# A change to a kernel

A Trainium2 kernel in Tile for eight cores. Each change is traced through the code before it is run; then its result is given, and at the end why.

## The inputs

From the reference program:

~~~python
D_MODEL = 1024
BATCH = 1
SEQ = 2048
DEPTH = 1
ATTN_HEADS = 16
ATTN_KV_HEADS = 4
HEAD_DIM = 64
ATTN_WIDTH = ATTN_HEADS * HEAD_DIM
KV_WIDTH = ATTN_KV_HEADS * HEAD_DIM
WINDOW = 128
BLOCK = 128
REL_BUCKETS = 32
REL_MAX_DIST = 128
SSM_EXPAND = 2
SSM_WIDTH = SSM_EXPAND * D_MODEL
SSM_HEAD_DIM = 64
SSM_HEADS = SSM_WIDTH // SSM_HEAD_DIM
SSM_GROUPS = 4
SSM_HEADS_PER_GROUP = SSM_HEADS // SSM_GROUPS
SSM_STATE = 128
CONV_WIDTH = 4
CHUNK = 128
XBC_WIDTH = SSM_WIDTH + 2 * SSM_GROUPS * SSM_STATE
DT_MIN = 0.001
DT_MAX = 0.1
N_BRANCH = 2
IN_WIDTH = ATTN_WIDTH + 2 * KV_WIDTH + ATTN_WIDTH + SSM_WIDTH + XBC_WIDTH + SSM_HEADS + N_BRANCH * D_MODEL
EPS = 1e-6
kernel_name = "hybrid_swa_sink_ssd_gated_merge"
_drawn_inputs = setup_float32
def setup_float32(seed: int = 0) -> dict:
    key = jax.random.key(0)
    ks = jax.random.split(key, 20)
    nrm = jax.random.normal
    L, D = DEPTH, D_MODEL
    dt0 = jnp.exp(jax.random.uniform(ks[12], (L, SSM_HEADS)) * (math.log(DT_MAX) - math.log(DT_MIN)) + math.log(DT_MIN))
    return {
        "x": nrm(ks[0], (BATCH, SEQ, D), jnp.float32),
        "c": nrm(ks[1], (BATCH, D), jnp.float32),
        "w_ada": nrm(ks[2], (L, D, 3 * D)) * (0.5 * D ** -0.5),
        "b_ada": 0.01 * nrm(ks[3], (L, 3 * D)),
        "norm_w": 1 + 0.02 * nrm(ks[4], (L, D)),
        "w_in": nrm(ks[5], (L, D, IN_WIDTH)) * D ** -0.5,
        "q_norm_w": 1 + 0.02 * nrm(ks[6], (L, HEAD_DIM)),
        "k_norm_w": 1 + 0.02 * nrm(ks[7], (L, HEAD_DIM)),
        "rel_bias": 0.5 * nrm(ks[8], (REL_BUCKETS, ATTN_HEADS)),
        "sinks": 0.5 * nrm(ks[9], (L, ATTN_HEADS)),
        "conv_w": nrm(ks[10], (L, CONV_WIDTH, XBC_WIDTH)) * CONV_WIDTH ** -0.5,
        "conv_b": 0.01 * nrm(ks[11], (L, XBC_WIDTH)),
        "dt_bias": dt0 + jnp.log(-jnp.expm1(-dt0)),
        "a_log": jnp.log(jax.random.uniform(ks[13], (L, SSM_HEADS), minval=1.0, maxval=16.0)),
        "d_skip": 1 + 0.1 * nrm(ks[14], (L, SSM_HEADS)),
        "ssm_norm_w": 1 + 0.02 * nrm(ks[15], (L, SSM_WIDTH)),
        "w_attn_proj": nrm(ks[16], (L, ATTN_WIDTH, D)) * ATTN_WIDTH ** -0.5,
        "w_ssm_proj": nrm(ks[17], (L, SSM_WIDTH, D)) * SSM_WIDTH ** -0.5,
        "w_out": nrm(ks[18], (L, D, D)) * D ** -0.5,
    }
def setup_float32(seed=0):
    import zlib
    import numpy as np
    out = dict(_drawn_inputs(seed))
    spreads = {}
    factors = {'b_ada': 8.0,
     'norm_w': 8.0,
     'q_norm_w': 8.0,
     'k_norm_w': 8.0,
     'rel_bias': 7.942,
     'sinks': 200.0,
     'conv_b': 64.0,
     'd_skip': 200.0,
     'ssm_norm_w': 200.0}
    for name, (base, spread) in spreads.items():
        noise = np.random.default_rng([zlib.crc32(name.encode()), seed]).standard_normal(out[name].shape)
        drawn = base * np.exp(spread * noise) if base else spread * noise
        out[name] = __import__('jax').numpy.asarray(drawn.astype(out[name].dtype))
    for name, factor in factors.items():
        out[name] = (out[name] * factor).astype(out[name].dtype)
    return out
def setup_inputs():
    return {k: jnp.asarray(v).astype(jnp.bfloat16) for k, v in setup_float32(0).items()}
~~~

## The kernel

This version passes the check below.

~~~python
import math
import numpy as np
import ml_dtypes
from concourse import mybir
import concourse.bass as bass
from concourse.masks import make_identity
from concourse.kernels.custom_comms.mesh import tile_mesh_allgather_device, tile_mesh_alltoall_device
F32 = mybir.dt.float32
BF = mybir.dt.bfloat16
AF = mybir.ActivationFunctionType
ALU = mybir.AluOpType
AX = mybir.AxisListType
EPS = 1e-6
GROUPS = [list(range(8))]
NEG = -1e30
C_Q, C_K, C_ZA, C_ZM, C_XBC, C_DT, C_G = 0, 1024, 1536, 2560, 4608, 7680, 7712
def input_shard_spec():
    ax = ("core_a", "core_b", "hbm")
    return {"w_ada": (None, None, ax), "b_ada": (None, ax)}
def _bucket(n):
    if n < 16:
        return n
    v = 16 + int(math.log(n / 16) / math.log(8.0) * 16)
    return min(v, 31)
from concourse.libnrt import PhysicalAddress, get_dma_mask_from_physical, logical_to_physical_core_id
def _ninc(arm):
    base = arm.logical - arm.logical % 8
    ph = [logical_to_physical_core_id(base + r, arm.node_id_4, trn_type="TRN2") for r in range(8)]
    return sum(bin(get_dma_mask_from_physical(p_, ph[0])).count("1") for p_ in ph)
def kernel(tc, ins, outs):
    nc = tc.nc
    V, S, T, G = nc.vector, nc.scalar, nc.tensor, nc.gpsimd
    ins = {k_: (v_[:, :, :] if len(v_.shape) == 3 else v_[:, :] if len(v_.shape) == 2 else v_[:]) for k_, v_ in ins.items()}
    x = ins["x"]
    w_in = ins["w_in"].rearrange("l (k p) n -> p (l k) n", p=128)
    w_at = ins["w_attn_proj"].rearrange("l (k p) n -> p (l k) n", p=128)
    w_ss = ins["w_ssm_proj"].rearrange("l (k p) n -> p (l k) n", p=128)
    w_ou = ins["w_out"].rearrange("l (k p) n -> p (l k) n", p=128)
    w_ada = ins["w_ada"].rearrange("l (k p) n -> p (l k) n", p=128)
    oh = np.zeros((128, 384), np.float32)
    for u in range(383):
        d = 255 - u
        if 0 <= d < 128:
            oh[_bucket(d), u] = 1.0
        else:
            oh[32, u] = NEG
    tri = np.triu(np.ones((128, 128), np.float32))
    bi = np.minimum(np.arange(128), np.where(np.arange(128) < 110, 128, 110 + (np.arange(128) - 110) // 2))
    cL = np.zeros((128, 128), np.float32)
    cR = np.zeros((128, 512), np.float32)
    cL[0:2] = 1.0
    for r in range(8):
        cR[2 + r, (r // 2) * 128:(r // 2 + 1) * 128] = 1.0
    for r in range(118):
        cL[10 + r] = -NEG * (bi > r)
        cR[10 + r] = np.tile(bi == r, 4)
    blk = np.kron(np.eye(2), np.ones((64, 64))) / 64.0
    eye = np.eye(128)
    cpk_np = np.concatenate([eye, eye[::-1], blk, tri, cL, oh, cR], axis=1)
    cpk_d = nc.inline_tensor(np.ascontiguousarray(cpk_np).astype(ml_dtypes.bfloat16), name="cpk_c")
    flag = np.ones((8, 128), np.float32)
    flag[0] = 0.0
    flag_d = nc.inline_tensor(flag, name="flag_c")
    bias_d = nc.dram_tensor("bias_scr", [16, 384], BF)
    ab_d = nc.dram_tensor("ab_scr", [2, 64, 256], BF)
    wait_d = nc.dram_tensor("wait_scr", [128, 3], F32)
    from contextlib import ExitStack
    with ExitStack() as es:
        es.enter_context(tc.manual_schedule(engines={nc.tensor.engine, nc.scalar.engine, nc.vector.engine, nc.sync.engine}))
        P = es.enter_context(tc.sbuf_pool(name="pers", bufs=1))
        R = es.enter_context(tc.sbuf_pool(name="ring", bufs=8))
        PS = es.enter_context(tc.psum_pool(name="ps", bufs=1))
        es1 = ExitStack()
        E1 = es1.enter_context(tc.sbuf_pool(name="ph1", bufs=1))
        def ps(tag, bufs, shape=(128, 512), dt=F32):
            return PS.tile(list(shape), dt, name=tag, tag=tag, bufs=bufs)
        def gps():
            return ps("g", 3)
        def tps():
            return ps("t", 2, (128, 1024), BF)
        S.preload_act_table_set("natural_log_exp_and_others")
        rowsC = P.tile([8, 128], BF, name="rowsC")
        nc.sync.dma_start(out=rowsC[:], in_=ins["c"].rearrange("b (k p) -> (b k) p", p=128))
        cpk = P.tile([128, 1536], BF, name="cpk")
        nc.scalar.dma_start(out=cpk[:, 0:128], in_=cpk_d[:, 0:128])
        wada = R.tile([128, 8, 384], BF, name="wada", tag="wch")
        nc.sync.dma_start(out=wada[:], in_=w_ada)
        pid = nc.sync.partition_id()
        xt = P.tile([128, 2, 1024], BF, name="xt")
        for t in range(2):
            nc.sync.dma_start(out=xt[:, t, :], in_=x[0, bass.ds(pid * 256 + t * 128, 128), :])
        xnh = R.tile([128, 4, 1024], BF, name="xnh", tag="wch")
        xh = xnh[:, 3, :]
        nc.sync.dma_start(out=xh, in_=x[0, bass.ds((pid * 256 + 1920) % 2048, 128), :])
        fl = P.tile([128, 1], F32, name="fl")
        nc.sync.dma_start(out=fl[:], in_=flag_d[bass.ds(pid, 1), :].rearrange("a p -> p a"))
        nc.sync.dma_start(out=cpk[:, 128:1536], in_=cpk_d[:, 128:1536])
        rowsB = P.tile([35, 128], BF, name="rowsB")
        nc.scalar.dma_start(out=rowsB[0:3, :], in_=ins["b_ada"].rearrange("b (k p) -> (b k) p", p=128))
        nc.scalar.dma_start(out=rowsB[3:11, :], in_=ins["norm_w"].rearrange("b (k p) -> (b k) p", p=128))
        nc.scalar.dma_start(out=rowsB[11:35, :], in_=ins["conv_b"].rearrange("b (k p) -> (b k) p", p=128))
        relb = E1.tile([33, 16], BF, name="relb")
        V.memset(relb[:], 1.0)
        G.dma_start(out=relb[0:32, :], in_=ins["rel_bias"])
        rowsA = E1.tile([98, 128], BF, name="rowsA")
        G.dma_start(out=rowsA[0:96, :], in_=ins["conv_w"].rearrange("l t (c p) -> (l t c) p", p=128))
        for r_, nm_ in ((96, "q_norm_w"), (97, "k_norm_w")):
            G.dma_start(out=rowsA[r_:r_ + 1, :].rearrange("p (a d) -> p a d", a=2), in_=ins[nm_].unsqueeze(1).to_broadcast([1, 2, 64]))
        def bcast_row(pool, name, ap, n):
            t = pool.tile([128, n], BF, name=name)
            G.dma_start(out=t[:], in_=(ap if len(ap.shape) == 2 else ap.unsqueeze(0)).to_broadcast([128, n]))
            return t
        dtb = bcast_row(P, "dtb", ins["dt_bias"], 32)
        alog = bcast_row(P, "alog", ins["a_log"], 32)
        snk = bcast_row(P, "snk", ins["sinks"], 16)
        dsk = bcast_row(P, "dsk", ins["d_skip"], 32)
        ident, flip, blk1, triB, cLt = (cpk[:, i * 128:(i + 1) * 128] for i in range(5))
        oht = cpk[0:33, 640:1024]
        cRt = cpk[:, 1024:1536]
        onesr = P.tile([1, 128], BF, name="onesr")
        V.memset(onesr[:], 1.0)
        ones32 = P.tile([128, 128], F32, name="ones32")
        V.memset(ones32[:], 1.0)
        epst = P.tile([128, 1], F32, name="epst")
        V.memset(epst[:], EPS)
        LT = P.tile([128, 16, 128], BF, name="LT", tag="LT", bufs=1)
        vx = E1.tile([128, 3, 4, 65], BF, name="vx")
        V.memset(vx[:], 1.0)
        def wcols(c):
            return w_in[:, :, c:c + 512]
        WL = [("kv", wcols(C_K)), ("q0", wcols(C_Q)), ("q1", wcols(C_Q + 512)), ("rr0", None), ("rr1", None)]
        zc = {"z%d" % c: wcols(C_ZM + c * 512 if c < 4 else C_ZA + (c - 4) * 512 if c < 6 else C_G + (c - 6) * 512) for c in range(10)}
        for nm_ in ("x4", "z6", "x5", "z7", "x0", "z8", "x1", "x2", "z9", "x3", "z4", "z5", "z0", "z1", "z2", "z3"):
            WL.append((nm_, zc[nm_] if nm_[0] == "z" else wcols(C_XBC + int(nm_[1]) * 512)))
        WL += [("a%d" % n, w_at[:, :, n * 512:(n + 1) * 512]) for n in range(2)]
        WL += [("s%d%d" % (kh, n), w_ss[:, kh * 8:(kh + 1) * 8, n * 512:(n + 1) * 512]) for n in range(2) for kh in range(2)]
        WL += [("o%d" % n, w_ou[:, :, n * 512:(n + 1) * 512]) for n in range(2)]
        W = {}
        wpos = [0]
        def ld(n=1):
            for _ in range(n):
                if wpos[0] >= len(WL):
                    return
                nm_, src_ = WL[wpos[0]]
                wpos[0] += 1
                if src_ is None:
                    W[nm_] = R.tile([128, 8, 512], BF, name="rr", tag="wch")
                    G.tensor_copy(W[nm_][:], cRt.unsqueeze(1).to_broadcast([128, 8, 512]))
                else:
                    W[nm_] = R.tile([128, 8, 512], BF, name="wch", tag="wch")
                    nc.sync.dma_start(out=W[nm_][:], in_=src_)
        pC = ps("s", 2, (128, 1024), BF)
        T.transpose(pC[:, 0:8], rowsC[:], ident[0:8, 0:8])
        cT = P.tile([128, 8], F32, name="cT")
        V.tensor_copy(cT[:], pC[:, 0:8])
        ce = P.tile([128, 8], F32, name="ce")
        S.activation(ce[:], cT[:], AF.Exp, scale=-1.0)
        V.tensor_scalar(ce[:], ce[:], 1.0, None, op0=ALU.add)
        V.reciprocal(ce[:], ce[:])
        cs = P.tile([128, 8], BF, name="cs")
        V.tensor_tensor(cs[:], ce[:], cT[:], op=ALU.mult)
        pB = ps("s", 2, (128, 1024), BF)
        T.transpose(pB[:, 0:35], rowsB[:], ident[0:35, 0:35])
        colB = P.tile([128, 35], F32, name="colB")
        V.tensor_copy(colB[:, 0:11], pB[:, 0:11])
        V.tensor_scalar(colB[:, 11:35], pB[:, 11:35], 0.5, None, op0=ALU.mult)
        mps = ps("v", 1)
        for j in range(3):
            for k in range(8):
                T.matmul(mps[:, j:j + 1], wada[:, k, j * 128:(j + 1) * 128], cs[:, k:k + 1], start=(k == 0), stop=(k == 7))
        mymod = P.tile([128, 3], F32, name="mymod")
        V.tensor_tensor(mymod[:], mps[:, 0:3], colB[:, 0:3], op=ALU.add)
        modT = P.tile([128, 8, 3], F32, name="modT")
        tile_mesh_allgather_device(tc, modT[:], mymod[:], "R p f -> S p R f", replica_groups=GROUPS)
        modc = modT[:].rearrange("p r f -> p (r f)")
        hT = P.tile([128, 8, 384], BF, name="hT")
        xall = [xt[:, 0, :], xt[:, 1, :], xh]
        ssx = P.tile([128, 3], F32, name="ssx")
        rsx = P.tile([128, 3], F32, name="rsx")
        S.activation(hT[:, 0:4, 0:256], xall[0].rearrange("p (a b) -> p a b", a=4), AF.Square, accum_out=ssx[:, 0:1])
        V.scalar_tensor_tensor(hT[:, 4:8, 0:256], xall[1].rearrange("p (a b) -> p a b", a=4), 1.0, xall[1].rearrange("p (a b) -> p a b", a=4), op0=ALU.mult, op1=ALU.mult, accum_out=ssx[:, 1:2])
        tpx = [tps(), tps(), ps("g", 3, (128, 1024), BF), ps("g", 3, (128, 1024), BF)]
        def xnorm(t):
            S.activation(rsx[:, t:t + 1], ssx[:, t:t + 1], AF.Ln, scale=1.0 / 1024, bias=epst[:])
            S.activation(rsx[:, t:t + 1], rsx[:, t:t + 1], AF.Exp, scale=-0.5)
            V.tensor_scalar(xnh[:, t, :], xall[t], rsx[:, t:t + 1], None, op0=ALU.mult)
        def xtr(t):
            for k in range(8):
                T.transpose(tpx[k // 4][:, (k % 4) * 256 + t * 128:(k % 4) * 256 + t * 128 + 128], xnh[:, t, k * 128:(k + 1) * 128], ident)
        xnorm(0)
        xtr(0)
        xnorm(1)
        S.activation(hT[:, 0:4, 0:256], xall[2].rearrange("p (a b) -> p a b", a=4), AF.Square, accum_out=ssx[:, 2:3])
        xtr(1)
        xnorm(2)
        for k in range(8):
            T.transpose(tpx[2 + k // 4][:, (k % 4) * 128:(k % 4 + 1) * 128], xnh[:, 2, k * 128:(k + 1) * 128], ident)
        wdt = P.tile([128, 8, 32], BF, name="wdt")
        nc.sync.dma_start(out=wdt[:], in_=w_in[:, :, C_DT:C_DT + 32])
        nc.sync.dma_start(out=wait_d[:, :], in_=mymod[:])
        ld(2)
        G.tensor_copy(LT[:], cLt.unsqueeze(1).to_broadcast([128, 16, 128]))
        g1 = P.tile([128, 8], F32, name="g1")
        V.scalar_tensor_tensor(g1[:], modc[:, 8:16], 1.0, colB[:, 3:11], op0=ALU.add, op1=ALU.mult)
        for kk in range(4):
            V.tensor_scalar(hT[:, kk, 128:384], tpx[0][:, kk * 256:kk * 256 + 256], g1[:, kk:kk + 1], modc[:, kk:kk + 1], op0=ALU.mult, op1=ALU.add)
            k = 4 + kk
            S.activation(hT[:, k, 128:384], tpx[1][:, kk * 256:kk * 256 + 256], AF.Identity, scale=g1[:, k:k + 1], bias=modc[:, k:k + 1])
        g1f = P.tile([128, 8], F32, name="g1f")
        V.tensor_scalar(g1f[:], g1[:], fl[:], None, op0=ALU.mult)
        sh1f = P.tile([128, 8], F32, name="sh1f")
        V.tensor_scalar(sh1f[:], modc[:, 0:8], fl[:], None, op0=ALU.mult)
        for kk in range(4):
            V.tensor_scalar(hT[:, kk, 0:128], tpx[2][:, kk * 128:(kk + 1) * 128], g1f[:, kk:kk + 1], sh1f[:, kk:kk + 1], op0=ALU.mult, op1=ALU.add)
            k = 4 + kk
            S.activation(hT[:, k, 0:128], tpx[3][:, kk * 128:(kk + 1) * 128], AF.Identity, scale=g1f[:, k:k + 1], bias=sh1f[:, k:k + 1])
        dps = ps("v", 1)
        for t in range(2):
            for k in range(8):
                T.matmul(dps[:, t * 32:t * 32 + 32], hT[:, k, 128 + t * 128:256 + t * 128], wdt[:, k, :], start=(k == 0), stop=(k == 7))
        bp = ps("s", 2)
        T.matmul(bp[0:16, 0:384], relb[:], oht, start=True, stop=True)
        bsm = E1.tile([16, 384], BF, name="bsm")
        V.tensor_copy(bsm[:], bp[0:16, 0:384])
        nc.scalar.dma_start(out=bias_d[:, :], in_=bsm[:])
        pA = ps("s", 2, (128, 1024), BF)
        T.transpose(pA[:, 0:98], rowsA[:], ident[0:98, 0:98])
        cw = P.tile([128, 98], F32, name="cw")
        V.tensor_scalar(cw[:, 0:96], pA[:, 0:96], 0.5, None, op0=ALU.mult)
        V.tensor_copy(cw[:, 96:98], pA[:, 96:98])
        wq8 = P.tile([128, 1], F32, name="wq8")
        V.tensor_scalar(wq8[:], cw[:, 96:97], 0.125, None, op0=ALU.mult)
        wk1 = cw[:, 97:98]
        fneg = P.tile([128, 1], F32, name="fneg")
        V.tensor_scalar(fneg[:], fl[:], 1.0, -NEG, op0=ALU.subtract, op1=ALU.mult)
        biasb = P.tile([128, 16, 256], BF, name="biasb", tag="bx", bufs=1)
        nc.sync.dma_start(out=biasb[:], in_=bass.AP(bias_d[:, :].tensor, 0, [[1, 128], [384, 16], [1, 256]]))
        ld(3)
        def sm(name, dt=F32, n=2):
            return P.tile([128, n, 32], dt, name=name)
        zdt, nzd, dt_, dtA, lnd = sm("zdt"), sm("nzd"), sm("dt_"), sm("dtA"), sm("lnd")
        Ac, tot, Ab, eA = sm("Ac"), sm("tot"), sm("Ab"), sm("eA", BF)
        w2, w2b = sm("w2", F32, 3), sm("w2b", BF, 3)
        dec0 = P.tile([128, 32], BF, name="dec0")
        tsum = P.tile([128, 32], F32, name="tsum")
        dect = P.tile([128, 32], F32, name="dect")
        eA1d = P.tile([128, 32], BF, name="eA1d")
        mine = P.tile([128, 8, 264], BF, name="mine")
        ea = P.tile([128, 32], F32, name="ea")
        ABs = E1.tile([64, 4, 128], BF, name="ABs")
        fl2 = lambda a: a[:].rearrange("p t h -> p (t h)")
        def dt1():
            V.tensor_tensor(zdt[:], dps[:, 0:64].rearrange("p (t h) -> p t h", t=2), dtb[:].unsqueeze(1).to_broadcast([128, 2, 32]), op=ALU.add)
            V.tensor_scalar(nzd[:], zdt[:], -1.0, None, op0=ALU.mult)
            V.tensor_tensor(nzd[:], nzd[:], zdt[:], op=ALU.min)
            S.activation(ea[:], alog[:], AF.Exp)
            S.activation(nzd[:], nzd[:], AF.Exp)
            S.activation(nzd[:], nzd[:], AF.Ln, bias=1.0)
            V.scalar_tensor_tensor(dt_[:], zdt[:], 0.0, nzd[:], op0=ALU.max, op1=ALU.add)
            V.tensor_tensor(dtA[:], dt_[:], ea[:].unsqueeze(1).to_broadcast([128, 2, 32]), op=ALU.mult)
            V.tensor_scalar(dtA[:], dtA[:], 60.0, None, op0=ALU.min)
            V.tensor_scalar(lnd[:], dt_[:], 1e-19, None, op0=ALU.max)
            S.activation(lnd[:], lnd[:], AF.Ln)
        def dt2():
            cps = ps("v", 1)
            T.matmul(cps[:, 0:64], triT[:], fl2(dtA), start=True, stop=True)
            T.matmul(cps[:, 64:128], ones32[:], fl2(dtA), start=True, stop=True)
            T.matmul(cps[0:64, 128:256], fl2(dtA), triT[:], start=True, stop=True)
            T.matmul(cps[0:64, 256:384], fl2(dtA), triT[:], start=True, stop=False)
            T.matmul(cps[0:64, 256:384], fl2(lnd), identf[:], start=False, stop=True)
            V.tensor_copy(ABs[:, 0, :], cps[0:64, 128:256])
            V.tensor_tensor(ABs[:, 1, :], cps[0:64, 128:256], ABs[:, 0, :], op=ALU.subtract)
            V.tensor_scalar(ABs[:, 2, :], cps[0:64, 256:384], -1.0, None, op0=ALU.mult)
            V.scalar_tensor_tensor(ABs[:, 3, :], cps[0:64, 256:384], -1.0, ABs[:, 2, :], op0=ALU.mult, op1=ALU.subtract)
            nc.scalar.dma_start(out=ab_d[:, :, :].rearrange("a h l -> h a l"), in_=ABs[:].rearrange("h (a s) l -> h a (s l)", a=2))
            V.tensor_copy(fl2(Ac), cps[:, 0:64])
            V.tensor_copy(fl2(tot), cps[:, 64:128])
        def dt3():
            V.tensor_tensor(Ab[:], Ac[:], lnd[:], op=ALU.add)
            V.tensor_tensor(w2[:, 0:2, :], Ab[:], tot[:], op=ALU.subtract)
            V.tensor_tensor(w2[:, 2, :], w2[:, 0, :], tot[:, 1, :], op=ALU.subtract)
            V.tensor_tensor(tsum[:], tot[:, 0, :], tot[:, 1, :], op=ALU.add)
            S.activation(eA[:], Ac[:], AF.Exp, scale=-1.0)
            S.activation(w2b[:], w2[:], AF.Exp)
            S.activation(dec0[:], tot[:, 0, :], AF.Exp, scale=-1.0)
            S.activation(dect[:], tsum[:], AF.Exp, scale=-1.0)
            abt = ab_d[:, :, :].tensor
            for t in range(2):
                nc.sync.dma_start(out=W["rr%d" % t][0:2], in_=bass.AP(abt, t * 32 * 256, [[128, 2], [256, 32], [1, 128]]))
            nc.sync.dma_start(out=LT[2:10], in_=bass.AP(abt, 64 * 256, [[128, 8], [1024, 16], [1, 128]]))
            ld(3)
            for j in range(8):
                V.tensor_copy(mine[:, j, 256:264].bitcast(F32), dect[:, j * 4:(j + 1) * 4])
            V.tensor_tensor(eA1d[:], eA[:, 1, :], dec0[:], op=ALU.mult)
        kT = E1.tile([128, 2, 384], BF, name="kT")
        qT = E1.tile([128, 8, 256], BF, name="qT")
        bias0 = E1.tile([128, 16, 128], BF, name="bias0")
        pend = []
        def norm1(pt_, n):
            sq = E1.tile([128, 512], BF, name="sq", bufs=2)
            S.activation(sq[:, 0:n], pt_[:, 0:n], AF.Square)
            return sq
        def norm2(pt_, n, wcol, dst, sq):
            mp = ps("v", 1)
            T.matmul(mp[:, 0:n], blk1, sq[:, 0:n], start=True, stop=True)
            rl = E1.tile([128, 512], F32, name="rl", bufs=1)
            S.activation(rl[:, 0:n], mp[:, 0:n], AF.Ln, bias=epst[:])
            S.activation(rl[:, 0:n], rl[:, 0:n], AF.Exp, scale=-0.5)
            V.scalar_tensor_tensor(dst, pt_[:, 0:n], wcol, rl[:, 0:n], op0=ALU.mult, op1=ALU.mult)
        def flush():
            while pend:
                norm2(*pend.pop(0))
        def vgroup(t):
            vp = gps()
            for k in range(8):
                T.matmul(vp[:, 0:256], hT[:, k, t * 128:(t + 1) * 128], W["kv"][:, k, 256:512], start=(k == 0), stop=(k == 7))
            V.tensor_copy(vx[:, t, :, 0:64], vp[:, 0:256].rearrange("p (h d) -> p h d", h=4))
        vgroup(1)
        dt1()
        triT = P.tile([128, 128], F32, name="triT")
        V.tensor_copy(triT[:], triB)
        identf = P.tile([128, 128], F32, name="identf")
        V.tensor_copy(identf[:], ident)
        vgroup(2)
        vgroup(0)
        for i in range(2):
            kp = gps()
            for k in range(8):
                T.matmul(kp[:, 0:384], W["kv"][:, k, i * 128:(i + 1) * 128], hT[:, k, :], start=(k == 0), stop=(k == 7))
            sq = norm1(kp, 384)
            if i == 0:
                dt2()
            flush()
            pend.append((kp, 384, wk1, kT[:, i, :], sq))
        dt3()
        ld()
        for i in range(2):
            wqv = W["q%d" % i][:].rearrange("p k (two c) -> p k two c", two=2)
            for jj in range(2):
                qp = gps() if (i, jj) == (1, 0) else ps("s", 2)
                for j2 in range(2):
                    j = jj * 2 + j2
                    for k in range(8):
                        for two in range(2):
                            T.matmul(qp[two * 64:two * 64 + 64, j2 * 256:(j2 + 1) * 256], wqv[:, k, two, j * 64:(j + 1) * 64], hT[:, k, 128:384], start=(k == 0), stop=(k == 7))
                sq = norm1(qp, 512)
                flush()
                if i == 0 and jj == 1:
                    V.tensor_scalar(bias0[:], biasb[:, :, 0:128], fneg[:], None, op0=ALU.add)
                pend.append((qp, 512, wq8[:], qT[:, i * 4 + jj * 2:i * 4 + jj * 2 + 2, :].rearrange("p a b -> p (a b)"), sq))
            ld()
        Ee = P.tile([128, 2, 32, 128], BF, name="Ee")
        epend = []
        def estep(t, hg):
            bcp = ps("t", 2)
            T.matmul(bcp[:], LT[:, t * 8 + hg, :], W["rr%d" % t][:, hg, :], start=True, stop=True)
            epend.append((t, hg, bcp))
            if hg == 7:
                ld()
        def eexp():
            while epend:
                t, hg, bcp = epend.pop(0)
                ev_ = Ee[:, t, hg * 4:hg * 4 + 4, :].rearrange("p a b -> p (a b)")
                S.activation(ev_, bcp[:], AF.Exp, scale=-1.0)
        ya = P.tile([128, 2, 16, 64], BF, name="ya")
        units = [(b, i, j2) for b in range(2) for i in range(2) for j2 in range(2)]
        ust = [dict() for _ in units]
        def at1(u):
            b, i, j2 = units[u]
            st = ust[u]
            sp = [ps("s", 2), ps("s", 2)]
            hb = [8 * i + 2 * j2, 8 * i + 4 + 2 * j2]
            for lh in range(2):
                if b == 0:
                    spv = sp[lh][:].rearrange("p (a b) -> p a b", a=2)
                    T.matmul(spv[:, :, 0:128], flip, bias0[:, hb[lh]:hb[lh] + 2, :], start=True, stop=False)
                    T.matmul(spv[:, :, 128:256], flip, biasb[:, hb[lh]:hb[lh] + 2, 128:256], start=False, stop=False)
                else:
                    T.matmul(sp[lh][:], flip, biasb[:, hb[lh]:hb[lh] + 2, :].rearrange("p a b -> p (a b)"), start=True, stop=False)
            for e in range(2):
                for lh in range(2):
                    T.matmul(sp[lh][:, e * 256:(e + 1) * 256], qT[lh * 64:lh * 64 + 64, i * 4 + 2 * j2 + e, b * 128:(b + 1) * 128],
                             kT[lh * 64:lh * 64 + 64, i, b * 128:b * 128 + 256], start=False, stop=(e == 1))
            mx = E1.tile([128, 2, 2], F32, name="mx", bufs=3)
            for lh in range(2):
                V.reduce_max(mx[:, lh, :], sp[lh][:].rearrange("p (a b) -> p a b", a=2), axis=AX.X)
            snkv = snk[:].rearrange("p (i lh j e) -> p i lh j e", i=2, lh=2, j=2)[:, i, :, j2, :]
            V.tensor_tensor(mx[:], mx[:], snkv, op=ALU.max)
            nm = E1.tile([128, 2, 2], F32, name="nm", bufs=3)
            V.tensor_scalar(nm[:], mx[:], -1.0, None, op0=ALU.mult)
            es_ = E1.tile([128, 2, 2], F32, name="es_", bufs=4)
            V.tensor_tensor(es_[:], nm[:], snkv, op=ALU.add)
            st.update(es_=es_, hb=hb, sp=sp, nm=nm)
        def at1x(u):
            st = ust[u]
            sp, nm, es_ = st["sp"], st["nm"], st["es_"]
            pr = E1.tile([128, 4, 256], BF, name="pr", bufs=2)
            for lh in range(2):
                for e in range(2):
                    S.activation(pr[:, lh * 2 + e, :], sp[lh][:, e * 256:(e + 1) * 256], AF.Exp, bias=nm[:, lh, e:e + 1])
            S.activation(es_[:], es_[:], AF.Exp)
            st["pr"] = pr
        def at2(u):
            st = ust[u]
            ptp = tps()
            for hh in range(4):
                for c in range(2):
                    T.transpose(ptp[:, (hh * 2 + c) * 128:(hh * 2 + c + 1) * 128], st["pr"][:, hh, c * 128:(c + 1) * 128], ident)
            pt = E1.tile([128, 8, 128], BF, name="pt", bufs=2)
            V.tensor_copy(pt[:].rearrange("p a b -> p (a b)"), ptp[:])
            st["pt"] = pt
        def at3(u):
            b, i, j2 = units[u]
            st = ust[u]
            pv = ps("v", 1)
            for hh in range(4):
                kvh = 2 * i + hh // 2
                for c in range(2):
                    T.matmul(pv[:, hh * 65:(hh + 1) * 65], st["pt"][:, hh * 2 + c, :], vx[:, b + c, kvh, :], start=(c == 0), stop=(c == 1))
            pvv = pv[:, 0:260].rearrange("p (a b) -> p a b", a=4)
            dn = E1.tile([128, 4], F32, name="dn", bufs=3)
            V.tensor_tensor(dn[:].unsqueeze(2), pvv[:, :, 64:65], st["es_"][:].rearrange("p a b -> p (a b)").unsqueeze(2), op=ALU.add)
            V.reciprocal(dn[:], dn[:])
            for lh in range(2):
                V.tensor_tensor(ya[:, b, st["hb"][lh]:st["hb"][lh] + 2, :], pvv[:, lh * 2:lh * 2 + 2, 0:64], dn[:, lh * 2:lh * 2 + 2].unsqueeze(2).to_broadcast([128, 2, 64]), op=ALU.mult)
        cv = E1.tile([128, 24, 256], BF, name="cv")
        pcv = []
        def cvfin():
            while pcv:
                xp, ct, tab = pcv.pop(0)
                V.scalar_tensor_tensor(tab[:], xp[:, 2:258], cw[:, 48 + ct:49 + ct], tab[:], op0=ALU.mult, op1=ALU.add)
                V.scalar_tensor_tensor(cv[:, ct, :], xp[:, 3:259], cw[:, 72 + ct:73 + ct], tab[:], op0=ALU.mult, op1=ALU.add)
        def zgroup(c, t, mid=None, hold=False):
            zp = gps()
            for k in range(8):
                T.matmul(zp[:], hT[:, k, 128 + t * 128:256 + t * 128], W["z%d" % c][:, k, :], start=(k == 0), stop=(k == 7))
            if t == 1:
                ld()
            if mid:
                mid()
            if c < 6 and hold:
                zpend.append((c, t, zp))
                return
            zev(c, t, zp)
        zpend = []
        def zev(c, t, zp):
            if c < 6:
                S.activation(zg[:, t, c * 512:(c + 1) * 512], zp[:], AF.Silu)
            else:
                S.activation(zg[:, t, c * 512:(c + 1) * 512], zp[:], AF.Tanh, scale=0.5)
        def xgroup(ct, mid, dv=False):
            c6, j = ct // 4, ct % 4
            xp = gps()
            for k in range(8):
                T.matmul(xp[:, 0:259], W["x%d" % c6][:, k, j * 128:(j + 1) * 128], hT[:, k, 125:384], start=(k == 0), stop=(k == 7))
            flush()
            mid()
            ta = E1.tile([128, 256], F32, name="ta", bufs=3)
            tb = E1.tile([128, 256], F32, name="tb", bufs=2)
            S.activation(ta[:], xp[:, 0:256], AF.Identity, scale=cw[:, ct:ct + 1], bias=colB[:, 11 + ct:12 + ct])
            if dv:
                cvfin()
                V.scalar_tensor_tensor(ta[:], xp[:, 1:257], cw[:, 24 + ct:25 + ct], ta[:], op0=ALU.mult, op1=ALU.add)
            else:
                S.activation(tb[:], xp[:, 1:257], AF.Copy, scale=cw[:, 24 + ct:25 + ct])
                G.tensor_tensor(ta[:], ta[:], tb[:], op=ALU.add)
                cvfin()
            pcv.append((xp, ct, ta))
            if j == 3:
                ld()
        zg = P.tile([128, 2, 5120], BF, name="zg")
        bcT = P.tile([128, 8, 256], BF, name="bcT")
        xsb = P.tile([128, 2, 2560], BF, name="xsb")
        cbs = P.tile([128, 8, 128], BF, name="cbs")
        gate = P.tile([128, 1024], BF, name="gate")
        pth = []
        def ctanh(c6, h):
            th = E1.tile([128, 512], F32, name="th", bufs=2)
            S.activation(th[:], cv[:, c6 * 4 + h * 2:c6 * 4 + h * 2 + 2, :].rearrange("p a b -> p (a b)"), AF.Tanh)
            pth.append((c6, h, th))
        def csil():
            while pth:
                c6, h, th = pth.pop(0)
                src = cv[:, c6 * 4 + h * 2:c6 * 4 + h * 2 + 2, :].rearrange("p a b -> p (a b)")
                dst = bcT[:, (c6 - 4) * 4 + h * 2:(c6 - 4) * 4 + h * 2 + 2, :].rearrange("p a b -> p (a b)") if c6 >= 4 else src
                V.scalar_tensor_tensor(dst, th[:], 1.0, src, op0=ALU.add, op1=ALU.mult)
        def gates(half):
                gp = ps("v", 1)
                for kk in range(4):
                    k = half * 4 + kk
                    T.matmul(gp[:, kk * 128:(kk + 1) * 128], modc[:, 16 + k:17 + k].to_broadcast([128, 128]), identf[:], start=True, stop=True)
                S.activation(gate[:, half * 512:(half + 1) * 512], gp[:], AF.Copy, scale=0.5)
        def cbm(t):
            cbp = ps("s", 2)
            for g in range(4):
                T.matmul(cbp[:, g * 128:(g + 1) * 128], bcT[:, g, t * 128:(t + 1) * 128], bcT[:, 4 + g, t * 128:(t + 1) * 128], start=True, stop=True)
            V.tensor_tensor(cbs[:, t * 4:(t + 1) * 4, :], cbp[:].rearrange("p (a b) -> p a b", a=4), triB.unsqueeze(1).to_broadcast([128, 4, 128]), op=ALU.mult)
        def mmul(t, g):
            ev_ = Ee[:, t, g * 8:(g + 1) * 8, :]
            V.tensor_tensor(ev_, ev_, cbs[:, t * 4 + g, :].unsqueeze(1).to_broadcast([128, 8, 128]), op=ALU.mult)
        def tokmaj(c5):
            src = bcT[:, 0:4, :] if c5 == 4 else cv[:, c5 * 4:c5 * 4 + 4, :]
            tp = tps()
            for t in range(2):
                for j in range(4):
                    T.transpose(tp[:, t * 512 + j * 128:t * 512 + (j + 1) * 128], src[:, j, t * 128:(t + 1) * 128], ident)
            dst, src_ = xsb[:, :, c5 * 512:(c5 + 1) * 512], tp[:].rearrange("p (t c) -> p t c", t=2)
            if c5 in (1, 2):
                S.activation(dst, src_, AF.Copy)
            else:
                V.tensor_copy(dst, src_)
        def xwts(g):
            xw = []
            for v in range(3):
                t = 1 if v == 1 else 0
                w = E1.tile([128, 8, 64], BF, name="xw%d" % v, tag=("sq", "sq", "rl")[v], bufs=(2, 2, 1)[v])
                (G if v == 0 else V).tensor_tensor(w[:], xsb[:, t, g * 512:(g + 1) * 512].rearrange("p (h d) -> p h d", h=8),
                                                   w2b[:, v, g * 8:(g + 1) * 8].unsqueeze(2).to_broadcast([128, 8, 64]), op=ALU.mult)
                xw.append(w[:].rearrange("p a b -> p (a b)"))
            return xw
        def states(g, xw):
            if g == 0:
                s0l.append(P.tile([128, 2048], BF, name="s0", tag="LT", bufs=1))
            sp1 = ps("s", 2)
            T.matmul(sp1[:], xsb[:, 1, 2048 + g * 128:2048 + (g + 1) * 128], xw[1], start=True, stop=False)
            T.matmul(sp1[:], xsb[:, 0, 2048 + g * 128:2048 + (g + 1) * 128], xw[2], start=False, stop=True)
            S.activation(mine[:, 2 * g:2 * g + 2, 0:256], sp1[:].rearrange("p (a b) -> p a b", a=2), AF.Copy)
            sp0 = ps("s", 2)
            T.matmul(sp0[:], xsb[:, 0, 2048 + g * 128:2048 + (g + 1) * 128], xw[0], start=True, stop=True)
            S.activation(s0l[0][:, g * 512:(g + 1) * 512], sp0[:], AF.Copy)
        xq = [c6 * 4 + j for c6 in (4, 5, 0, 1, 2, 3) for j in range(4)]
        gq = [(c, t) for c in range(6, 10) for t in range(2)]
        eq = [(t, hg) for t in range(2) for hg in range(8)]
        zq = [(4, 0), (4, 1), (5, 0), (5, 1)]
        tq = {}
        for k_, c6 in enumerate((4, 5, 0, 1, 2, 3)):
            a_, b_ = ((8, 9), (12, 13), (16, 17), (24, 25), (28, 29), (32, 33))[k_]
            tq[a_], tq[b_] = (c6, 0), (c6, 1)
        xw = {}
        s0l = []
        def tok(c5):
            tokmaj(c5)
            if c5 < 4:
                xw[c5] = xwts(c5)
        post = {i_: [] for i_ in range(40)}
        post[2].append(lambda: gates(0))
        post[3].append(lambda: gates(1))
        post[18].append(lambda: tok(4))
        post[20] += [lambda: cbm(0), lambda: cbm(1)]
        for g_, (a_, b_) in enumerate(((22, 28), (26, 29), (30, 33))):
            post[a_].append(lambda g_=g_: tok(g_))
            post[b_].append(lambda g_=g_: states(g_, xw[g_]))
        for g_, a_ in enumerate((24, 28, 32, 34)):
            post[a_].append(lambda g_=g_: mmul(0, g_))
        post[35].append(lambda: tok(3))
        ASTART = 2
        for i in range(32 + 4):
            u, ph = divmod(i - ASTART, 4)
            def mid():
                if i == 1:
                    S.preload_act_table_set("exp_and_others")
                if i % 4 == 3 and i < 32:
                    cvfin()
                eexp()
                if ph == 1 and 0 <= u < 8:
                    at1x(u)
                if i in tq:
                    ctanh(*tq[i])
                if i == 33:
                    S.preload_act_table_set("silu_and_others")
            if i < 32:
                if i % 4 == 3:
                    zgroup(*gq.pop(0), mid)
                else:
                    xgroup(xq.pop(0), mid, dv=i % 4 == 2 and i < 22)
            else:
                zgroup(*zq.pop(0), mid, hold=True)
                if i == 32:
                    cvfin()
            csil()
            if i >= 33:
                while zpend:
                    zev(*zpend.pop(0))
            for _ in range((1, 0, 2, 0)[ph]):
                if eq and i >= 4:
                    estep(*eq.pop(0))
            if ph == 0 and 0 <= u < 8:
                at1(u)
            elif ph == 1 and 0 <= u - 1 < 8:
                at3(u - 1)
            elif ph == 3 and 0 <= u < 8:
                at2(u)
            for f_ in post[i]:
                f_()
        eexp()
        xda = P.tile([128, 2, 32, 64], BF, name="xda", tag="bx", bufs=1)
        for t in range(2):
            for g in range(4):
                G.tensor_tensor(xda[:, t, g * 8:(g + 1) * 8, :], xsb[:, t, g * 512:(g + 1) * 512].rearrange("p (h d) -> p h d", h=8), dsk[:, g * 8:(g + 1) * 8].unsqueeze(2).to_broadcast([128, 8, 64]), op=ALU.mult)
        def rstd(t):
            S.activation(rg[:, t, :], ssg[:, t, :], AF.Ln, scale=1.0 / 512, bias=epst[:])
            S.activation(rg[:, t, :], rg[:, t, :], AF.Exp, scale=-0.5)
        def ynorm(t, g):
            yg = zg[:, t, g * 512:(g + 1) * 512]
            V.scalar_tensor_tensor(yg, yg, rg[:, t, g:g + 1], nw_row[:, g * 512:(g + 1) * 512], op0=ALU.mult, op1=ALU.mult)
        def aproj(t, n):
            pp = gps()
            for k in range(8):
                T.matmul(pp[:], yaT[t][:, k, :], W["a%d" % n][:, k, :], start=(k == 0), stop=(k == 7))
            m = zg[:, t, 3072 + n * 512:3584 + n * 512]
            V.scalar_tensor_tensor(m, m, 1.0, pp[:], op0=ALU.add, op1=ALU.mult)
        yT = [None, None]
        def ytr(t):
            yT[t] = E2.tile([128, 16, 128], BF, name="yT", bufs=2)
            for half in range(2):
                tp = tps()
                for j in range(8):
                    T.transpose(tp[:, j * 128:(j + 1) * 128], zg[:, t, (half * 8 + j) * 128:(half * 8 + j + 1) * 128], ident)
                S.activation(yT[t][:, half * 8:(half + 1) * 8, :].rearrange("p a b -> p (a b)"), tp[:], AF.Copy)
        def sproj(t, n):
            pp = gps()
            for k in range(16):
                T.matmul(pp[:], yT[t][:, k, :], W["s%d%d" % (k // 8, n)][:, k % 8, :], start=(k == 0), stop=(k == 15))
            m = zg[:, t, 3072 + n * 512:3584 + n * 512]
            m2 = zg[:, t, 4096 + n * 512:4608 + n * 512]
            V.scalar_tensor_tensor(m2, m2, 1.0, pp[:], op0=ALU.add, op1=ALU.mult)
            V.tensor_tensor(m, m, m2, op=ALU.add)
        mT = [None, None]
        def mtr(t, n):
            if n == 0:
                mT[t] = E2.tile([128, 8, 128], BF, name="mT", bufs=2)
            tp = tps()
            for j in range(4):
                T.transpose(tp[:, j * 128:(j + 1) * 128], zg[:, t, 3072 + n * 512 + j * 128:3072 + n * 512 + (j + 1) * 128], ident)
            S.activation(mT[t][:, n * 4:n * 4 + 4, :].rearrange("p a b -> p (a b)"), tp[:, 0:512], AF.Copy)
        ot = [None, None]
        opp = {}
        def oproj(t, n, halves=(0, 1)):
            if n == 0 and 0 in halves:
                ot[t] = E2.tile([128, 1024], BF, name="ot", bufs=2)
            if 0 in halves:
                opp[t, n] = gps()
            pp = opp[t, n]
            for k in (k_ for h_ in halves for k_ in range(h_ * 4, h_ * 4 + 4)):
                T.matmul(pp[:], mT[t][:, k, :], W["o%d" % n][:, k, :], start=(k == 0), stop=(k == 7))
            if 1 not in halves:
                return
            V.tensor_tensor(ot[t][:, n * 512:(n + 1) * 512], pp[:], xt[:, t, n * 512:(n + 1) * 512], op=ALU.add)
        evs = {}
        def prep():
            for t in range(2):
                evs[0, t] = Ee[:, t].rearrange("p (r a) c -> p r (a c)", r=8)
            evs[1, 0] = xsb[:].rearrange("p t c -> p (t c)")[:, 0:4096].rearrange("p (r c) -> p r c", r=8)
            evs[1, 1] = xda[:].rearrange("p t h d -> p (t h d)").rearrange("p (r c) -> p r c", r=8)
        def sendall():
            pieces = [(0, 0), (0, 1), (1, 0), (1, 1)]
            for arm in tc.SwitchCoreId([mybir.EngineType.Pool]):
                r = arm.logical % 8
                dst = logical_to_physical_core_id(arm.logical - r, arm.node_id_4, trn_type="TRN2")
                pa = PhysicalAddress.from_phys(dst)
                for t, n in pieces:
                    cc.remote_dma(evs[t, n][:, r, :], ot[t][:, n * 512:(n + 1) * 512], remote_sem=cc.sems[t * 2 + n], pid=pa.pnc, routing_id=pa.rid,
                                  dma_engine_mask=get_dma_mask_from_physical(arm.pa.phys, dst))
                if r == 0:
                    for t, n in pieces:
                        cc.wait_inc(cc.sems[t * 2 + n], _ninc(arm), acquire=[evs[t, n]])
            for t, n in pieces:
                nc.sync.dma_start(out=outs[0].rearrange("b (r t p) d -> (b t) p r d", t=2, p=128)[t][:, :, n * 512:(n + 1) * 512], in_=evs[t, n])
        zgroup(0, 0)
        states(3, xw[3])
        es1.close()
        E2 = es.enter_context(tc.sbuf_pool(name="ph2", bufs=1))
        recv = E2.tile([128, 8, 264], BF, name="recv")
        tile_mesh_alltoall_device(tc, recv[:], mine[:], replica_groups=GROUPS)
        hout = E2.tile([128, 8, 256], BF, name="hout")
        V.memset(hout[:, 0, :], 0.0)
        htmp = E2.tile([128, 4, 64], F32, name="htmp")
        hin = E2.tile([128, 8, 256], BF, name="hin")
        hinv = hin[:].rearrange("p a b -> p (a b)")
        nw_row = bcast_row(E2, "nw_row", ins["ssm_norm_w"], 2048)
        ssg = E2.tile([128, 2, 4], F32, name="ssg")
        rg = E2.tile([128, 2, 4], F32, name="rg")
        def scan():
            for r in range(7):
                if r == 0:
                    V.tensor_copy(hout[:, 1, :], recv[:, 0, 0:256])
                else:
                    V.tensor_tensor(htmp[:], hout[:, r, :].rearrange("p (a b) -> p a b", a=4), recv[:, r, 256:264].bitcast(F32).unsqueeze(2).to_broadcast([128, 4, 64]), op=ALU.mult)
                    V.tensor_tensor(hout[:, r + 1, :], htmp[:].rearrange("p a b -> p (a b)"), recv[:, r, 0:256], op=ALU.add)
            tile_mesh_alltoall_device(tc, hin[:], hout[:], replica_groups=GROUPS)
        def hview(ap):
            return ap.rearrange("p (a b) -> p a b", a=8)
        def u1(g):
            yo = ps("s", 2)
            T.matmul(yo[:], bcT[:, 4 + g, 128:256], s0l[0][:, g * 512:(g + 1) * 512], start=True, stop=True)
            u = E2.tile([128, 8, 64], BF, name="u", bufs=4)
            V.tensor_tensor(u[:], hview(yo[:]), eA[:, 1, g * 8:(g + 1) * 8].unsqueeze(2).to_broadcast([128, 8, 64]), op=ALU.mult)
            G.tensor_tensor(xda[:, 1, g * 8:(g + 1) * 8, :], xda[:, 1, g * 8:(g + 1) * 8, :], u[:], op=ALU.add)
        def yd(t, g):
            yp = ps("t", 2)
            for h in range(8):
                T.matmul(yp[:, h * 64:(h + 1) * 64], Ee[:, t, g * 8 + h, :], xsb[:, t, g * 512 + h * 64:g * 512 + (h + 1) * 64], start=(h == 0), stop=(h == 7))
            ydt = E2.tile([128, 8, 64], BF, name="ydt", bufs=4)
            S.activation(ydt[:].rearrange("p a b -> p (a b)"), yp[:], AF.Copy)
            G.tensor_tensor(xda[:, t, g * 8:(g + 1) * 8, :], xda[:, t, g * 8:(g + 1) * 8, :], ydt[:], op=ALU.add)
        def yA(t, gs):
            tt = []
            for g in gs:
                yo = ps("s", 2)
                T.matmul(yo[:], bcT[:, 4 + g, t * 128:(t + 1) * 128], hinv[:, g * 512:(g + 1) * 512], start=True, stop=True)
                t1 = E2.tile([128, 8, 64], BF, name="t1", bufs=3)
                er = eA[:, 0, :] if t == 0 else eA1d[:]
                V.tensor_tensor(t1[:], hview(yo[:]), er[:, g * 8:(g + 1) * 8].unsqueeze(2).to_broadcast([128, 8, 64]), op=ALU.mult)
                tt.append(t1)
            for g, t1 in zip(gs, tt):
                V.tensor_tensor(t1[:], t1[:], xda[:, t, g * 8:(g + 1) * 8, :], op=ALU.add)
            for g, t1 in zip(gs, tt):
                yg = zg[:, t, g * 512:(g + 1) * 512]
                V.tensor_tensor(yg, t1[:].rearrange("p a b -> p (a b)"), yg, op=ALU.mult)
                jk = E2.tile([128, 512], BF, name="jk")
                S.activation(jk[:], yg, AF.Square, accum_out=ssg[:, t, g:g + 1])
        yaT = [None, None]
        def yat(t):
            yag = zg[:, t, 2048:3072]
            V.tensor_tensor(yag, ya[:, t].rearrange("p a b -> p (a b)"), yag, op=ALU.mult)
        def yat2(t):
            yag = zg[:, t, 2048:3072]
            yaT[t] = E2.tile([128, 8, 128], BF, name="yaT", bufs=2)
            tp = tps()
            for j in range(8):
                T.transpose(tp[:, j * 128:(j + 1) * 128], yag[:, j * 128:(j + 1) * 128], ident)
            S.activation(yaT[t][:].rearrange("p a b -> p (a b)"), tp[:], AF.Copy)
        zgroup(1, 0)
        yat(0)
        yat(1)
        yd(0, 0)
        yd(0, 1)
        mmul(1, 0)
        mmul(1, 1)
        zgroup(2, 0)
        scan()
        yd(0, 2)
        yd(0, 3)
        yat2(0)
        zgroup(3, 0)
        yat2(1)
        u1(0)
        u1(1)
        mmul(1, 2)
        mmul(1, 3)
        zgroup(0, 1)
        u1(2)
        u1(3)
        yd(1, 0)
        yd(1, 1)
        zgroup(1, 1)
        yd(1, 2)
        yd(1, 3)
        zgroup(2, 1)
        zgroup(3, 1)
        yA(0, (0, 1))
        S.preload_act_table_set("natural_log_exp_and_others")
        aproj(0, 0)
        yA(0, (2, 3))
        rstd(0)
        aproj(0, 1)
        for n in range(2):
            for k in range(8):
                G.tensor_tensor(W["o%d" % n][:, k, :], W["o%d" % n][:, k, :], gate[:, n * 512:(n + 1) * 512], op=ALU.mult)
        for g in range(4):
            ynorm(0, g)
        yA(1, (0, 1))
        aproj(1, 0)
        ytr(0)
        yA(1, (2, 3))
        rstd(1)
        aproj(1, 1)
        for g in range(4):
            ynorm(1, g)
        sproj(0, 0)
        ytr(1)
        sproj(0, 1)
        prep()
        cc = es.enter_context(tc.collective(replica_groups=GROUPS, shared_outs=list(evs.values()), sems=4))
        mtr(0, 0)
        sproj(1, 0)
        mtr(0, 1)
        oproj(0, 0)
        oproj(0, 1)
        mtr(1, 0)
        sproj(1, 1)
        oproj(1, 0, (0,))
        mtr(1, 1)
        oproj(1, 1, (0,))
        oproj(1, 0, (1,))
        oproj(1, 1, (1,))
        sendall()
~~~

## The check

Each version is built for the chip and then run in the instruction-level simulator with its race detector on. The run must end, and the outputs must be finite and agree with the reference within bounds. A version can fail by a data race, a semaphore race, a deadlock, NaN or inf, wrong values, a read of memory that it has not written, or a refusal by the build. The simulator fills memory that was never written with NaN and refuses most reads of bytes that still belong to an earlier tile. Tile gives a tile its slot at its first write; tiles of one tag take their slots in the order in which the code first writes them, while other ready work may be reordered; a deadlock over slots is found when the kernel is built.

## Change 1, to the kernel above

~~~diff
--- before.py
+++ after.py
@@ -534,7 +534,7 @@
         zq = [(4, 0), (4, 1), (5, 0), (5, 1)]
         tq = {}
         for k_, c6 in enumerate((4, 5, 0, 1, 2, 3)):
-            a_, b_ = ((8, 9), (12, 13), (16, 17), (24, 25), (28, 29), (32, 33))[k_]
+            a_, b_ = ((8, 9), (12, 13), (16, 17), (22, 23), (27, 28), (32, 33))[k_]
             tq[a_], tq[b_] = (c6, 0), (c6, 1)
         xw = {}
         s0l = []
@@ -545,9 +545,9 @@
         post = {i_: [] for i_ in range(40)}
         post[2].append(lambda: gates(0))
         post[3].append(lambda: gates(1))
-        post[18].append(lambda: tok(4))
+        post[17].append(lambda: tok(4))
         post[20] += [lambda: cbm(0), lambda: cbm(1)]
-        for g_, (a_, b_) in enumerate(((22, 28), (26, 29), (30, 33))):
+        for g_, (a_, b_) in enumerate(((21, 28), (25, 29), (29, 33))):
             post[a_].append(lambda g_=g_: tok(g_))
             post[b_].append(lambda g_=g_: states(g_, xw[g_]))
         for g_, a_ in enumerate((24, 28, 32, 34)):
@@ -562,8 +562,6 @@
                 if i % 4 == 3 and i < 32:
                     cvfin()
                 eexp()
-                if ph == 1 and 0 <= u < 8:
-                    at1x(u)
                 if i in tq:
                     ctanh(*tq[i])
                 if i == 33:
@@ -581,15 +579,17 @@
             if i >= 33:
                 while zpend:
                     zev(*zpend.pop(0))
-            for _ in range((1, 0, 2, 0)[ph]):
+            for _ in range((0, 2, 1, 0)[ph]):
                 if eq and i >= 4:
                     estep(*eq.pop(0))
             if ph == 0 and 0 <= u < 8:
                 at1(u)
+            elif ph == 3 and 0 <= u < 8:
+                at2(u)
             elif ph == 1 and 0 <= u - 1 < 8:
                 at3(u - 1)
-            elif ph == 3 and 0 <= u < 8:
-                at2(u)
+            elif ph == 2 and 0 <= u < 8:
+                at1x(u)
             for f_ in post[i]:
                 f_()
         eexp()
~~~

### Trace

1. The diff, hunk by hunk.
 - `tq`: tanh trips move from (24, 25) to (22, 23) for c6=1 and from (28, 29) to (27, 28) for c6=2; touches `cv` and `th` (2 slots).
 - `post`: `tok(4)` 18→17, `tok(0)` 22→21, `tok(1)` 26→25, `tok(2)` 30→29; touches PSUM tag "t", `xsb`, and `xw` tiles on tags "sq" (2 slots) and "rl" (1). `states` stay at 28, 29, 33.
 - `mid`: `at1x` is removed from phase 1.
 - Trip tail: `estep` counts become (0, 2, 1, 0); `at1x(u)` goes to phase 2. Touches PSUM tags "s" and "t", and `pr`, `nm`, `es_`.

2. Are the tanh inputs ready? For c6=1, `xgroup` runs at i=16, 17, 18, 20. Channel 7 is queued at 20 and finished by `cvfin` in i=21, before 22. For c6=2 the trips are 21, 22, 24, 25; channel 11 is finished at 26, before `ctanh(2,1)` at 28. `tok(0)` at 21 follows `csil` at 17, `tok(1)` at 25 follows 23, `tok(2)` at 29 follows 28. Every producer is printed earlier.

3. Can "t" run out? Phase 1 now takes both slots with two esteps; the next trip's `eexp()` frees them. Phase 2 takes one, freed in phase 3's `mid` before `at2`. Trips 17, 21, 25 and 29 are all phase 3, with one `ptp` and one `tp`. `tok(3)` at 35 is phase 1, but `eq` empties at i=24 (1 at 4, then 2+1 per four trips: 16 at 24). Two slots suffice.

4. Does the weight ring suffer? The eighth estep of t=0 moves from i=12 to i=15, delaying that `ld()`. x3 is now loaded at 14 and needed at 26. Each `ld()` still follows a last reader of some "wch" tile. The last estep stays at 24, before `s0` takes tag "LT" at 28. Closed.

5. Attention lifetimes: `at1(u)` at 4u+2, `at1x(u)` at 4u+4, `at2(u)` at 4u+5, `at3(u)` at 4u+7. For u=7: 30, 32, 33, 35, all inside the loop. The Exp at 32 precedes the silu preload at 33. `cbm` at 20 takes "s" after `at1x(4)` in the same trip. These names all exist before they are read.

6. Now `xw`. `tag=("sq", "sq", "rl")[v], bufs=(2, 2, 1)[v]`: one `xwts` fills both "sq" slots and the "rl" slot. `xwts(0)` at 21 fills them; their readers are the matmuls of `states(0)` at 28. `xwts(1)` at 25 needs the same slots. Its v=1 and v=2 writes are on the vector engine, whose order is fixed by `tc.manual_schedule`. So the vector queue stands still at trip 25 until `states(0)` has read `xw[0]`.

7. Is that alone fatal? In the old order `tok(1)` was at 26, after `at1(6)` in that trip, so the vector work of `at1(6)` (`reduce_max`, `nm`, `es_`) already preceded the stall. The scalar exps of `at1x(6)` at 27 could run, free both "s" slots, and let `states(0)` proceed at 28. The stall resolved itself.

8. In the new order `tok(1)` stands at 25, before `at1(6)` at 26. What does `states(0)` need at 28? `sp1 = ps("s", 2)`. Both "s" slots were taken by `sp = [ps("s", 2), ps("s", 2)]` of `at1(6)` at 26, after `at1(5)` gave them up at 24. They are released only after `V.reduce_max(mx[:, lh, :], sp[lh]...)` and the exps with `bias=nm[...]`. Those vector instructions sit behind the stalled `xwts(1)` writes.

9. The cycle: `xwts(1)` on vector waits for the `states(0)` matmuls to free "sq" and "rl"; `sp1` waits for the "s" slots of `at1(6)`; these wait for `reduce_max` and `nm` on vector; those follow `xwts(1)` in vector order. The Trainium skill's PSUM page describes the vector queue as strict FIFO, so nothing overtakes on the chip either. GpSimd's v=0 write adds no free slot: `xw0` of group 0 is read by `sp0`, also in `states(0)`.

10. `tok(2)` at 29: `post[29]` gets `states(1)` first (g_=1) and `tok(2)` next (g_=2), so that reuse has its reader ahead of it and is sound.

11. Forecast: the slot cycle at trips 25 to 28 depends on no timing, so it should be met first, most likely when the build allocates slots. No race or wrong value was found to compete with it.

Verdict before the run: it deadlocks (chance of passing: 4 in 100).

### Result

The version deadlocked.

~~~text
concourse.bass_interp.DeadlockException: Deadlock detected!
Tile xda_1754 (needed by I-1755, InstTensorTensor from kernel.py::599) is waiting for a slot of tag 'bx' of pool 'pers' (bufs=1); all of that tag's slots are held by biasb_307.
Tile xw0_1436 (needed by I-1437, InstTensorTensor from kernel.py::517) is waiting for a slot of tag 'sq' of pool 'ph1' (bufs=2); all of that tag's slots are held by xw0_1293, xw1_1295.
Tile wch_1601 (needed by I-1602, InstDMACopy from kernel.py::151) is waiting for a slot of tag 'wch' (without tag= or offset=, a tile's tag is its name) of pool 'ring' (bufs=8); all of that tag's slots are held by wch_1034, wch_1063, wch_1070, wch_1233, wch_1343, wch_1387, wch_1413, wch_884.
Tile s_1527 (needed by I-1528, InstMatmult from kernel.py::525) is waiting for a slot of tag 's' (without tag= or offset=, a tile's tag is its name) of pool 'ps' (bufs=2); all of that tag's slots are held by s_1458, s_1459.
If the tiles on a line above must be live at the same time, raise bufs= for their tag or give some of them another tag.
Core 0, ins I-1439, InstTensorTensor from kernel.py::517 deadlocked waiting for instruction I-1437, InstTensorTensor from kernel.py::517 to start in instruction I-1439
Core 0, ins I-1441, InstTensorTensor from kernel.py::517 deadlocked waiting for instruction I-1439, InstTensorTensor from kernel.py::517 to start in instruction I-1441
Core 0, ins I-1456, InstTensorScalarPtr from kernel.py::431 deadlocked waiting for instruction I-1441, InstTensorTensor from kernel.py::517 to start in instruction I-1456
Core 0, ins I-1457, InstTensorScalarPtr from kernel.py::432 deadlocked waiting for instruction I-1456, InstTensorScalarPtr from kernel.py::431 to complete in instruction I-1457
Core 0, ins I-1467, InstTensorReduce from kernel.py::386 deadlocked waiting for instruction I-1457, InstTensorScalarPtr from kernel.py::432 to start in instruction I-1467
[cut]
~~~

## Trying a fix

Steps 8 and 9 found this: `xw0_1436` waits on `xw0_1293` and `xw1_1295`; `s_1527` waits on `s_1458` and `s_1459`; I-1467 is a stalled `InstTensorReduce`. `states(0)` must precede `tok(1)` and `at1(6)`. Trip 25 suffices, keeping `tok(1)` early.

~~~diff
--- before.py
+++ after.py
@@ -548,5 +548,5 @@
         post[17].append(lambda: tok(4))
         post[20] += [lambda: cbm(0), lambda: cbm(1)]
-        for g_, (a_, b_) in enumerate(((21, 28), (25, 29), (29, 33))):
+        for g_, (a_, b_) in enumerate(((21, 25), (25, 29), (29, 33))):
             post[a_].append(lambda g_=g_: tok(g_))
             post[b_].append(lambda g_=g_: states(g_, xw[g_]))
~~~

`post[25]` receives `states(0)` before `tok(1)`, so the readers of `xw[0]` precede the reuse. Both "s" slots were given up by `at1x(5)` at 24 and are evacuated before `at1(6)`. The new risk is `s0` on tag "LT": the sixteenth estep falls at 24, one trip earlier, so it holds. The "bx" and "wch" waits should be consequences; a second fault hidden behind the deadlock remains possible. Chance of passing: 90 in 100.

The patched version passed the check.

The run confirms that `states(0)` ahead of `tok(1)` ends the slot cycle and that no second fault stops the check; the patched version was not run on a chip. The patch cures the fault and keeps everything that the change moved. Only the 28, which the change had left as it was, becomes 25, so `states(0)` comes three trips earlier than in the first kernel. "`states(0)` must precede `tok(1)` and `at1(6)`" is too strong: the first kernel passes with `tok(1)` after `at1(6)`, both at 26, another place to mend.

## Why change 1 failed

The deciding rule, from the code's `tc.manual_schedule` and the message, is that an engine under manual order does not pass a write that waits for a slot. What frees that slot must therefore not need anything queued behind the write on the same engine.

The tags and counts of `xwts` are the same in the first passing kernel. There `tok(1)` came after `at1(6)` in trip 26, so the maxima were already ahead of the stall on the vector engine.

On a chip. The build stops while the instructions are being ordered, so no program exists and nothing reaches a chip.

The trace in hindsight. The forecast was right. Steps 6 to 9 decided it, and the recount agrees with the trips they name. The message adds a link that step 9 passed over: I-1437, the write that needs `xw0_1436`, is the v=0 write, and I-1439, likely the v=1 write on the vector engine, waits for it to start. Both tiles have the tag "sq", whose first writes keep the order of the code. The result confirms the slot cycle left as a forecast in step 11. The patched version passed, so the stuck "bx" and "wch" tiles were consequences of that cycle and hid no second fault that the check finds.

To carry over. When a change moves the producer of a rotating tile earlier, or the readers of the tiles before it later, under a manual engine order, find the readers that free its slots and list what those readers need, directly or through further waits. If for every slot of the tag that includes work that itself waits behind the producer, the order is a cycle.
